# A change to a kernel

A Trainium2 kernel in Tile. Each change is traced through the code before it is run; then its result is given, and at the end why.

## The inputs

From the reference program:

~~~python
D_MODEL = 1024
BATCH = 1
SEQ = 1024
DEPTH = 1
GRID_W = 64
CTX_LEN = 256
N_FOURIER_GROUPS = 4
FOURIER_GROUP_W = 128
FOURIER_W = N_FOURIER_GROUPS * FOURIER_GROUP_W
N_HEADS = 8
QK_NOPE = 64
QK_ROPE = 32
HEAD_QK = QK_NOPE + QK_ROPE
V_DIM = 64
Q_LORA = 256
KV_LORA = 128
MLA_W = N_HEADS * V_DIM
N_BRANCH = 2
D_FF = 4 * D_MODEL
D_IN = FOURIER_W + Q_LORA + KV_LORA + QK_ROPE + N_BRANCH * D_MODEL
ROPE_THETA = 10000.0
Q_BLOCK = 128
EPS = 1e-6
kernel_name = "hybrid_fourier_mla_dit_block"
_drawn_inputs = setup_inputs
def setup_inputs(seed: int = 0) -> dict:
    key = jax.random.key(seed)
    ks = jax.random.split(key, 24)
    D, L = D_MODEL, DEPTH
    def w(k, shape, fan_in, mult=1.0):
        return jax.random.normal(k, shape, jnp.float32) * (mult * fan_in ** -0.5)
    def gain(k, shape):
        return 1.0 + 0.05 * jax.random.normal(k, shape, jnp.float32)
    return {
        "x": jax.random.normal(ks[0], (BATCH, SEQ, D), jnp.float32),
        "c": jax.random.normal(ks[1], (BATCH, D), jnp.float32),
        "ctx": jax.random.normal(ks[2], (BATCH, CTX_LEN, D), jnp.float32),
        "c_ctx": jax.random.normal(ks[3], (D,), jnp.float32),
        "ada_w": w(ks[4], (L, D, 6 * D), D, 0.5),
        "ada_b": 0.02 * jax.random.normal(ks[5], (L, 6 * D), jnp.float32),
        "norm1_g": gain(ks[6], (L, D)),
        "norm2_g": gain(ks[7], (L, D)),
        "w_in": w(ks[8], (L, D, D_IN), D),
        "b_gate": 0.02 * jax.random.normal(ks[9], (L, N_BRANCH * D), jnp.float32),
        "w_fourier": w(ks[10], (L, FOURIER_W, D), FOURIER_W),
        "q_norm_g": gain(ks[11], (L, Q_LORA)),
        "w_qb": w(ks[12], (L, Q_LORA, N_HEADS * HEAD_QK), Q_LORA),
        "kv_norm_g": gain(ks[13], (L, KV_LORA)),
        "w_kvb": w(ks[14], (L, KV_LORA, N_HEADS * (QK_NOPE + V_DIM)), KV_LORA),
        "q_gain": gain(ks[15], (L, HEAD_QK)),
        "k_gain": gain(ks[16], (L, HEAD_QK)),
        "w_mla_o": w(ks[17], (L, MLA_W, D), MLA_W),
        "w_out": w(ks[18], (L, D, D), D),
        "w_up": w(ks[19], (L, D, D_FF), D),
        "w_down": w(ks[20], (L, D_FF, D), D_FF),
    }
def setup_inputs(seed=0):
    import zlib
    import numpy as np
    out = dict(_drawn_inputs(seed))
    spreads = {}
    factors = {'ctx': 8.0,
     'c_ctx': 6.662,
     'norm1_g': 7.972,
     'b_gate': 23.109,
     'q_norm_g': 8.0,
     'w_qb': 3.945,
     'kv_norm_g': 8.0,
     'q_gain': 8.0,
     'k_gain': 8.0,
     'norm2_g': 4.965}
    for name, (base, spread) in spreads.items():
        noise = np.random.default_rng([zlib.crc32(name.encode()), seed]).standard_normal(out[name].shape)
        drawn = base * np.exp(spread * noise) if base else spread * noise
        out[name] = __import__('jax').numpy.asarray(drawn.astype(out[name].dtype))
    for name, factor in factors.items():
        out[name] = (out[name] * factor).astype(out[name].dtype)
    return out
~~~

## The kernel

This version passes the check below. Parts that the changes do not touch are left out, as marked.

~~~python
import math
from contextlib import ExitStack, nullcontext
import concourse.bass as bass
import concourse.tile as tile
from concourse import mybir
from concourse._compat import with_exitstack
from concourse.masks import make_identity
F32 = mybir.dt.float32
F32R = mybir.dt.float32r
F16 = mybir.dt.float16
BF16 = mybir.dt.bfloat16
I32 = mybir.dt.int32
AF = mybir.ActivationFunctionType
ALU = mybir.AluOpType
AX = mybir.AxisListType
P = 128
T = 1024
HF = 512
NC_ = 256
KB = 8
NH = 8
EPS = 1e-6
ADAB, N1G, N2G, BG, QNG, KVNG, QG, KG, KN = 0, 48, 56, 64, 80, 82, 83, 84, 85
LN_PS = 14.0 * math.log(2.0)
@with_exitstack
def hybrid_layer_kernel(ctx, tc, xT, ctxT, cvec, cctx, adaw, smalls, w_in4, w_in, w_qb, w_kvk, w_kvv, w_fo, w_f64,
                        w_mo, w_out, w_up, w_dn, tab, cch, sch, cpos, spos, alt, out):
    nc = tc.nc
    cst = ctx.enter_context(tc.tile_pool(name="cst", bufs=1))
    heap = ctx.enter_context(tc.tile_pool(name="heap", bufs=1))
    ps = ctx.enter_context(tc.tile_pool(name="ps", bufs=1, space=bass.MemoryType.PSUM))
    dp = ctx.enter_context(tc.tile_pool(name="dp", bufs=1, space=bass.MemoryType.DRAM))
    cnt = [0]
    def nm(s):
        cnt[0] += 1
        return f"{s}{cnt[0]}"
    def U(shape=(P, HF), dt=F32):
        return heap.tile(list(shape), dt, name=nm("u"), tag="u", bufs=58)
    def Tm(shape=(P, HF), dt=F32):
        return heap.tile(list(shape), dt, name=nm("t"), tag="t", bufs=8)
    def AB(shape, dt=F32):
        return heap.tile(list(shape), dt, name=nm("ab"), tag="ab", bufs=5)
    PB = {"p0": 2, "p1": 2, "p2": 2, "p4": 2}
    CYC = ["p0", "p1", "p2", "p4"]
    cyc = [0]
    def PS(tag=None, shape=(P, HF)):
        if tag is None:
            tag = CYC[cyc[0] % 4]
            cyc[0] += 1
        return ps.tile(list(shape), F32, name=nm("ps"), tag=tag, bufs=PB[tag])
    def D(shape, dt=F32):
        return dp.tile(list(shape), dt, name=nm("d"))
    def f32(ap):
        return ap.bitcast(F32)
    def mm(o, l, r, start, stop):
        return nc.tensor.matmul(o, lhsT=l, rhs=r, start=start, stop=stop)
    def mm3(o, trip, start=True, stop=True):
        n = len(trip)
        m0 = None
        for i, (lh, ll, rh, rl) in enumerate(trip):
            m = mm(o, lh, rh, start and i == 0, False)
            m0 = m0 or m
            mm(o, lh, rl, False, False)
            mm(o, ll, rh, False, stop and i == n - 1)
        return m0.ins
    def tt(o, a, b, op, eng=None):
        (eng or nc.vector).tensor_tensor(out=o, in0=a, in1=b, op=op)
    def stt(o, a, s, b, op0, op1):
        nc.vector.scalar_tensor_tensor(out=o, in0=a, scalar=s, in1=b, op0=op0, op1=op1)
    def act(o, i, f, **k):
        nc.scalar.activation(out=o, in_=i, func=f, **k)
    def split(src, h, l, eng=None):
        act(h, src, AF.Copy)
        tt(l, src, f32(h), ALU.subtract, eng)
    def wsplit(src, rows=P, cols=T, eng=None):
        raw = heap.tile([rows, cols], F32, name=nm("wr"), tag="wr", bufs=2)
        nc.sync.dma_start(out=raw, in_=src)
        h = heap.tile([rows, cols], F32R, name=nm("wh"), tag="wh", bufs=3)
        l = heap.tile([rows, cols], F32R, name=nm("wl"), tag="wl", bufs=3)
        split(raw, h, l, eng)
        return h, l
    def rchain(pin, inv, rows, n, mk):
        v = mk((rows, n))
        nc.vector.tensor_scalar(out=v, in0=pin, scalar1=inv, scalar2=EPS, op0=ALU.mult, op1=ALU.add)
        y = mk((rows, n))
        act(y, v, AF.Abs_reciprocal_sqrt)
        s = mk((rows, n))
        act(s, y, AF.Square)
        stt(v, v, -0.5, s, ALU.mult, ALU.mult)
        stt(s, v, 1.5, y, ALU.add, ALU.mult)
        return s
    sm = cst.tile([P, 86], F32, name="sm")
    nc.sync.dma_start(out=sm, in_=smalls)
    ones = cst.tile([P, P], F32, name="ones")
    nc.vector.memset(ones, 1.0)
    onesr = cst.tile([P, P], F32R, name="onesr")
    act(onesr, ones, AF.Copy)
    ident = cst.tile([P, P], F32, name="ident")
    make_identity(nc, ident)
    adam = cst.tile([P, 48], F32, name="adam")
    adac = cst.tile([P, 16], F32, name="adac")
    ax = cst.tile([P, 8], F32, name="ax")
    ac = cst.tile([P, 8], F32, name="ac")
    ax2 = cst.tile([P, 8], F32, name="ax2")
    g1h = cst.tile([P, 8], F32, name="g1h")
    bg2 = cst.tile([P, 16], F32, name="bg2")
    nc.vector.tensor_scalar_mul(out=bg2, in0=sm[:, BG:BG + 16], scalar1=0.5)
    qgs = cst.tile([P, 1], F32, name="qgs")
    nc.vector.tensor_scalar_mul(out=qgs, in0=sm[:, QG:QG + 1], scalar1=96.0 ** -0.5)
    lnps = cst.tile([P, 1], F32, name="lnps")
    nc.vector.memset(lnps, LN_PS)
    selq = cst.tile([P, 15], F32, name="selq")
    nc.vector.memset(selq, 0.0)
    nc.vector.memset(selq[:, 7:8], 1.0)
    selk = cst.tile([P, 14], F32, name="selk")
# ... lines 116 to 118 left out
    def ada(sil, blk, col, mk="wr"):
        bias = sm[:, ADAB + blk:ADAB + blk + 1]
        if mk == "u":
            for i in range(2):
                raw = U()
                nc.sync.dma_start(out=raw, in_=adaw[blk][:, i * HF:(i + 1) * HF])
                junk = Tm((P, HF), BF16)
                nc.vector.tensor_tensor_reduce(out=junk, in0=raw, in1=sil[i], scale=1.0,
                                               scalar=col if i else bias, op0=ALU.mult, op1=ALU.add, accum_out=col)
            return
        raw = AB((P, T)) if mk == "ab" else heap.tile([P, T], F32, name=nm("wr"), tag="wr", bufs=2)
        nc.sync.dma_start(out=raw, in_=adaw[blk])
        junk = Tm((P, T), BF16)
        nc.vector.tensor_tensor_reduce(out=junk, in0=raw, in1=sil, scale=1.0, scalar=bias,
                                       op0=ALU.mult, op1=ALU.add, accum_out=col)
    def stats_mm(o, sqs):
        for i, s in enumerate(sqs):
            mm(o, ones, s, i == 0, i == len(sqs) - 1)
    def modul(xk, a, R, b, h, l, n=HF, pool=False):
        t = Tm((P, n))
        stt(t, xk, a, R, ALU.mult, ALU.mult)
        if pool:
            act(t, t, AF.Identity, bias=b)
            split(t, h, l, nc.gpsimd)
            return
        act(h, t, AF.Identity, bias=b)
        stt(l, t, b, f32(h), ALU.add, ALU.subtract)
    gate_d = [[D([P, HF]) for _ in range(2)] for _ in range(16)]
    wq_d = [[D([96, HF]) for _ in range(2)] for _ in range(NH)]
    CN = [HF, HF, NC_]
    CO = [0, HF, T]
    wk_d = [D([P, T + NC_]) for _ in range(4)]
    kro_d = D([32, T + NC_])
    rq_d = [D([8, HF]) for _ in range(2)]
    rk_d = D([8, T + NC_])
    p_d = [D([P, 514]) for _ in range(2)] + [D([4, 514])]
    q_d = [D([P, HF]) for _ in range(2)]
    events = []
    def at(t, fn):
        cnt[0] += 1
        events.append((t, cnt[0], fn))
    def advance(t):
        while True:
            e = min((e for e in events if e[0] <= t), default=None)
            if e is None:
                return
            events.remove(e)
            e[2]()
    MANUAL = {mybir.EngineType.PE, mybir.EngineType.SP, mybir.EngineType.DVE, mybir.EngineType.Activation,
              mybir.EngineType.Pool}
    rows = [U((1, HF)) for _ in range(4)]
    sil = heap.tile([P, T], F32, name="sil", tag="sil", bufs=1)
    silc = U(), U()
    xs = [[U() for _ in range(KB)] for _ in range(2)]
    hxh = [[None, None] for _ in range(KB)]
    hxl = [[None, None] for _ in range(KB)]
    wk8 = [None] * KB
    R01 = [None, None]
    acc4 = [[None] * 4 for _ in range(2)]
    def silu_rows():
        for i in range(4):
            nc.sync.dma_start(out=rows[i], in_=(cvec, cctx)[i // 2][:, i % 2 * HF:(i % 2 + 1) * HF])
    def silu_of(i):
        p = PS(("p0", "p1")[i // 2])
        mm(p, ones[0:1, :], rows[i], True, True)
        act(sil[:, i * HF:(i + 1) * HF] if i < 2 else silc[i - 2], p, AF.Silu)
    def stat_plan(half, ts):
        x = {}
        def sq(j):
            x[j] = [Tm(), Tm()]
            for i in range(2):
                act(x[j][i], xs[half][2 * j + i], AF.Square)
        def mms(j):
            if j == 0:
                x["p"] = PS("p2")
            mm(x["p"], ones, x[j][0], j == 0, j == 3)
        def c1():
            x["v"], x["y"], x["s"] = U(), U(), U()
            nc.vector.tensor_scalar(out=x["v"], in0=x["p"], scalar1=1.0 / T, scalar2=EPS, op0=ALU.mult, op1=ALU.add)
        def c2():
            act(x["y"], x["v"], AF.Abs_reciprocal_sqrt)
            act(x["s"], x["y"], AF.Square)
        def c3():
            stt(x["v"], x["v"], -0.5, x["s"], ALU.mult, ALU.mult)
            stt(x["s"], x["v"], 1.5, x["y"], ALU.add, ALU.mult)
            R01[half] = x["s"]
        for j in range(4):
            at(ts[j], lambda j=j: sq(j))
            at(ts[j] + 1.2, lambda j=j: tt(x[j][0], x[j][0], x[j][1], ALU.add))
            at(ts[j] + 1.9, lambda j=j: mms(j))
        at(ts[3] + 2.6, c1)
        at(ts[3] + 3.3, c2)
        at(ts[3] + 4.9, c3)
    def ada_plan(k, t):
        raw = {}
        def load(i):
            raw[i] = AB((P, T))
            nc.sync.dma_start(out=raw[i], in_=adaw[8 - 8 * i + k])
        def red(i):
            blk = 8 - 8 * i + k
            junk = Tm((P, T), BF16)
            nc.vector.tensor_tensor_reduce(out=junk, in0=raw[i], in1=sil, scale=1.0,
                                           scalar=sm[:, ADAB + blk:ADAB + blk + 1], op0=ALU.mult, op1=ALU.add,
                                           accum_out=adam[:, blk:blk + 1])
            if i == 0:
                stt(ax[:, k:k + 1], adam[:, 8 + k:9 + k], 1.0, sm[:, N1G + k:N1G + k + 1], ALU.add, ALU.mult)
        for i in range(2):
            at(t + 1.46 * i - DL, lambda i=i: load(i))
            at(t + 1.46 * (i + 1), lambda i=i: red(i))
    wpair = [None]
    def w_plan(k, t):
        x = {}
        def load():
            x["r"] = Tm()
            nc.sync.dma_start(out=x["r"], in_=w_in4[k])
        def high():
            if k < 6:
                if k % 2 == 0:
                    wpair[0] = (heap.tile([P, 2, HF], F32R, name=nm("wh"), tag="wh", bufs=3),
                                heap.tile([P, 2, HF], F32R, name=nm("wl"), tag="wl", bufs=3))
                wk8[k] = wpair[0][0][:, k % 2], wpair[0][1][:, k % 2]
            else:
                wk8[k] = U(dt=F32R), U(dt=F32R)
            act(wk8[k][0], x["r"], AF.Copy)
        at(t - DL, load)
        at(t + 0.8, high)
        at(t + 1.5, lambda: tt(wk8[k][1], x["r"], f32(wk8[k][0]), ALU.subtract, nc.gpsimd))
    def hx_plan(k, half, t, tm):
        x = {}
        def scale():
            x["t"] = Tm()
            stt(x["t"], xs[half][k], ax[:, k:k + 1], R01[half], ALU.mult, ALU.mult)
        def high():
            hxh[k][half], hxl[k][half] = U(dt=F32R), U(dt=F32R)
            act(x["t"], x["t"], AF.Identity, bias=adam[:, k:k + 1])
            act(hxh[k][half], x["t"], AF.Copy)
        def low():
            tt(hxl[k][half], x["t"], f32(hxh[k][half]), ALU.subtract, nc.gpsimd if half else nc.vector)
        def prod():
            wh, wl = wk8[k]
            for b, tag in enumerate(("p0", "p1", "p2", "p4")):
                if k == 0:
                    acc4[half][b] = PS(tag)
                mm3(acc4[half][b], [(wh[:, b * P:(b + 1) * P], wl[:, b * P:(b + 1) * P], hxh[k][half],
                                     hxl[k][half])], k == 0, k == KB - 1)
        at(t, scale)
        at(t + 0.7, high)
        at(t + 2, low)
        at(tm, prod)
    DL = 3.5
    at(-1, silu_rows)
    for i in range(4):
        at(2.6 + 0.9 * i, lambda i=i: silu_of(i))
    for half, base in ((0, 2.6), (1, 12.2)):
        for k in range(KB):
            at(base + 0.73 * k - DL, lambda half=half, k=k: nc.sync.dma_start(
                out=xs[half][k], in_=xT[k][:, half * HF:(half + 1) * HF]))
        stat_plan(half, [base + 1.46 * (j + 1) + 0.6 for j in range(4)])
    for k in range(KB):
        t = 8.5 if k == 0 else 18 + 3.64 * (k - 1)
        ada_plan(k, t)
        w_plan(k, t + 2.9)
        for half in range(2):
            ta = 14.6 if k == 0 and half == 0 else 21.7 + 5.1 * max(k - 1, 0) + 2.5 * half - (0.5 if k == 0 else 0)
            hx_plan(k, half, ta, ta + 3)
    with tc.manual_schedule(engines=MANUAL):
        advance(1000)
    def wlist(w):
        return [w[0][:, k * P:(k + 1) * P] for k in range(KB)], [w[1][:, k * P:(k + 1) * P] for k in range(KB)]
    def blk_mm(o, w, ah, al):
        wh, wl = w if isinstance(w[0], list) else wlist(w)
        mm3(o, [(wh[k], wl[k], ah[k], al[k]) for k in range(len(ah))])
    hx_h = [[hxh[k][hf] for k in range(KB)] for hf in range(2)]
    hx_l = [[hxl[k][hf] for k in range(KB)] for hf in range(2)]
    kvl_h, kvl_l = [None] * 3, [None] * 3
    ql_h = [[None] * 2, [None] * 2]
    ql_l = [[None] * 2, [None] * 2]
    krsq = [None] * 3
    def copy_out(pt, n, mk):
        raw = mk((P, n))
        act(raw, pt[:, :n], AF.Copy)
        return raw
    def kv_evac(raw, c):
        n = CN[c]
        sq = Tm((P, n))
        act(sq, raw, AF.Square)
        pst = PS("p0")
        mm(pst[:, :n], ones, sq, True, True)
        R = rchain(pst[:, :n], 1.0 / P, P, n, Tm)
        stt(raw, raw, sm[:, KVNG:KVNG + 1], R, ALU.mult, ALU.mult)
        kvl_h[c], kvl_l[c] = U((P, n), F32R), U((P, n), F32R)
        split(raw, kvl_h[c], kvl_l[c])
    def kr_evac(pt, c):
        n = CN[c]
        sq = U((P, n))
        act(sq[64:96], pt[64:96, :n], AF.Square)
        krsq[c] = sq
        o = Tm((P, n))
        if c < 2:
            t2 = Tm((P, n))
            tb = Tm()
            nc.sync.dma_start(out=tb, in_=tab[:, c * HF:(c + 1) * HF])
            stt(o[64:96], pt[64:96, :n], sm[64:96, KG:KG + 1], tb[64:96], ALU.mult, ALU.mult)
            stt(t2[64:96], pt[96:128, :n], sm[96:128, KG:KG + 1], tb[96:128], ALU.mult, ALU.mult)
            tt(o[64:96], o[64:96], t2[64:96], ALU.add)
        else:
            nc.vector.tensor_scalar_mul(out=o[64:96], in0=pt[64:96, :n], scalar1=sm[64:96, KG:KG + 1])
        nc.sync.dma_start(out=kro_d[:, CO[c]:CO[c] + n], in_=o[64:96])
    def ql_evac(pts, c):
        raws, sqs = pts, []
        for raw in raws:
            sq = Tm()
            act(sq, raw, AF.Square)
            sqs.append(sq)
        pst = PS("p0")
        stats_mm(pst, sqs)
        R = rchain(pst, 1.0 / 256, P, HF, Tm)
        for i in range(2):
            stt(raws[i], raws[i], sm[:, QNG + i:QNG + i + 1], R, ALU.mult, ALU.mult)
            ql_h[c][i], ql_l[c][i] = U(dt=F32R), U(dt=F32R)
            split(raws[i], ql_h[c][i], ql_l[c][i])
    kvr = [copy_out(acc4[c][0], HF, U) for c in range(2)]
    for c in range(2):
        kr_evac(acc4[c][1], c)
    qlr = [[copy_out(p, HF, U) for p in acc4[c][2:4]] for c in range(2)]
    for c in range(2):
        kv_evac(kvr[c], c)
        ql_evac(qlr[c], c)
    ccht = cst.tile([P, 65], F32, name="ccht")
    nc.sync.dma_start(out=ccht, in_=cch)
    scht = cst.tile([P, 64], F32, name="scht")
    nc.sync.dma_start(out=scht, in_=sch)
    Ah, Al = AB((P, 4, 260), F32R), AB((P, 4, 260), F32R)
    Bh, Bl = AB((P, 4, 256), F32R), AB((P, 4, 256), F32R)
    a5 = U((1, 2, 260), F32R)
    gcyc = [0]
    def gtag():
        gcyc[0] += 1
        return ("p0", "p1")[gcyc[0] % 2]
    def f_group(g):
        w = wsplit(w_in[4 + g])
        pts = []
        for hf in (1, 0):
            p = PS(gtag())
            blk_mm(p, w, hx_h[hf], hx_l[hf])
            pts.append(p)
            if hf == 1:
                f1 = Tm()
                act(f1, p, AF.Copy)
        p0 = pts[1]
        fe, fo = Tm(), Tm()
        act(fe[:, 0:1], p0[:, 0:1], AF.Copy)
        nc.gpsimd.memset(fo[:, 0:1], 0.0)
        tt(fe[:, 1:], p0[:, 1:], f1[:, 1:], ALU.add)
        tt(fo[:, 1:], p0[:, 1:], f1[:, 1:], ALU.subtract)
        pa, pb = PS("p2"), PS("p2")
        pav = pa[:, 0:260].rearrange("p (n c) -> p n c", c=65)
        pbv = pb[:, 0:256].rearrange("p (n c) -> p n c", c=64)
        p5 = PS("p1")
        mm(p5[0:1, 0:65], f1[:, 0:1], ccht, True, True)
        for n in range(4):
            mm(pav[:, n], fe[:, n * P:(n + 1) * P], ccht, True, True)
            mm(pbv[:, n], fo[:, n * P:(n + 1) * P], scht, True, True)
        for o, i in ((Ah[:, :, g * 64:(g + 1) * 64], pav[:, :, 0:64]), (Ah[:, :, 256 + g:257 + g], pav[:, :, 64:65]),
                     (Bh[:, :, g * 64:(g + 1) * 64], pbv),
                     (a5[:, 0, g * 64:(g + 1) * 64], p5[0:1, 0:64]), (a5[:, 0, 256 + g:257 + g], p5[0:1, 64:65])):
            act(o, i, AF.Copy)
        for o, i, h in ((Al[:, :, g * 64:(g + 1) * 64], pav[:, :, 0:64], Ah[:, :, g * 64:(g + 1) * 64]),
                        (Al[:, :, 256 + g:257 + g], pav[:, :, 64:65], Ah[:, :, 256 + g:257 + g]),
                        (Bl[:, :, g * 64:(g + 1) * 64], pbv, Bh[:, :, g * 64:(g + 1) * 64]),
                        (a5[:, 1, g * 64:(g + 1) * 64], p5[0:1, 0:64], a5[:, 0, g * 64:(g + 1) * 64]),
                        (a5[:, 1, 256 + g:257 + g], p5[0:1, 64:65], a5[:, 0, 256 + g:257 + g])):
            tt(o, i, f32(h), ALU.subtract)
    def gate(i, after=(None, None)):
        w = wsplit(w_in[8 + i])
        for hf in range(2):
            p = PS("p4")
            with (tc.issue_after(after[hf]) if after[hf] is not None else nullcontext()):
                blk_mm(p, w, hx_h[hf], hx_l[hf])
            g = heap.tile([P, HF], F32, name=nm("g"), tag="g", bufs=1)
            act(g, p, AF.Tanh, scale=0.5, bias=bg2[:, i:i + 1])
            nc.sync.dma_start(out=gate_d[i][hf], in_=g)
    def dft_c():
        th, tl = [], []
        for n in range(4):
            raw = Tm((P, 514))
            nc.sync.dma_start(out=raw, in_=cpos[n])
            h, l = U((P, 514), F32R), U((P, 514), F32R)
            split(raw, h, l)
            th.append(h)
            tl.append(l)
        raw = Tm((1, 514))
        nc.sync.dma_start(out=raw, in_=alt)
        ar = Tm((1, 514), F32R)
        act(ar, raw, AF.Copy)
        for m, (lo, hi) in enumerate(((0, 128), (128, 256), (256, 260))):
            M = hi - lo
            s = Tm((M, 514))
            for c0, c1 in ((0, 258), (258, 514)):
                p = PS("p2")
                o = p[0:M, 0:c1 - c0]
                mm3(o, [(Ah[:, n, lo:hi], Al[:, n, lo:hi], th[n][:, c0:c1], tl[n][:, c0:c1]) for n in range(4)],
                    True, False)
                mm(o, a5[:, 0, lo:hi], ar[:, c0:c1], False, False)
                mm(o, a5[:, 1, lo:hi], ar[:, c0:c1], False, True)
                act(s[:, c0:c1], o, AF.Copy)
            nc.sync.dma_start(out=p_d[m], in_=s)
    def dft_s():
        th, tl = [], []
        for n in range(4):
            raw = Tm()
            nc.sync.dma_start(out=raw, in_=spos[n])
            h, l = U((P, HF), F32R), U((P, HF), F32R)
            split(raw, h, l)
            th.append(h)
            tl.append(l)
        for m in range(2):
            p = PS("p2")
            mm3(p, [(Bh[:, n, m * P:(m + 1) * P], Bl[:, n, m * P:(m + 1) * P], th[n], tl[n]) for n in range(4)])
            s = Tm()
            act(s, p, AF.Copy)
            nc.sync.dma_start(out=q_d[m], in_=s)
    def context():
        for k in range(KB):
            ada(silc, 8 + k, adac[:, 8 + k:9 + k], "u")
            stt(ac[:, k:k + 1], adac[:, 8 + k:9 + k], 1.0, sm[:, N1G + k:N1G + k + 1], ALU.add, ALU.mult)
            ada(silc, k, adac[:, k:k + 1], "u")
            yield
        cr = []
        pst = PS("p0")
        for j in range(4):
            c = U((P, 2, NC_))
            for i in range(2):
                nc.sync.dma_start(out=c[:, i], in_=ctxT[2 * j + i])
            cr.append(c)
            sq = Tm((P, 2, NC_))
            act(sq, c, AF.Square)
            for i in range(2):
                mm(pst[:, :NC_], ones, sq[:, i], j == 0 and i == 0, j == 3 and i == 1)
        R = rchain(pst[:, :NC_], 1.0 / T, P, NC_, Tm)
        yield
        hch, hcl = [], []
        for j in range(4):
            h, l = U((P, 2, NC_), F32R), U((P, 2, NC_), F32R)
            for i in range(2):
                k = 2 * j + i
                modul(cr[j][:, i], ac[:, k:k + 1], R, adac[:, k:k + 1], h[:, i], l[:, i], NC_)
                hch.append(h[:, i])
                hcl.append(l[:, i])
        for b, ev in ((0, kv_evac), (1, kr_evac)):
            w = wsplit(w_in[b])
            p = PS("p2")
            blk_mm(p[:, :NC_], w, hch, hcl)
            ev(copy_out(p, NC_, Tm) if ev is kv_evac else p, 2)
            yield
    VT = [None] * 5
    inv8 = cst.tile([P, 8], F32, name="inv8")
    def kv_prep():
# ... lines 477 to 480 left out
        s8 = cst.tile([P, 8], F32, name="s8")
        nc.vector.tensor_reduce(out=s8, in_=sq.rearrange("p (h d) -> p h d", d=64), op=ALU.add, axis=AX.X)
        p8 = PS("p0")
        mm(p8[:, 0:8], ones, s8, True, True)
        nc.vector.tensor_scalar(out=s8, in0=p8[:, 0:8], scalar1=float(P), scalar2=1e-30, op0=ALU.mult, op1=ALU.max)
        act(s8, s8, AF.Sqrt)
        nc.vector.tensor_single_scalar(out=inv8.bitcast(I32), in_=s8.bitcast(I32), scalar=0x7F800000,
# ... lines 488 to 491 left out
        tt(wv.rearrange("p (h d) -> p h d", d=64), wv.rearrange("p (h d) -> p h d", d=64),
           s8.unsqueeze(2).broadcast_to([P, 8, 64]), ALU.mult)
        wvh, wvl = U(dt=F32R), U(dt=F32R)
        split(wv, wvh, wvl)
        wk = Tm()
        nc.sync.dma_start(out=wk, in_=w_kvk)
        wkh, wkl = U(dt=F32R), U(dt=F32R)
        split(wk, wkh, wkl)
        yield
        for j in range(5):
            VT[j] = AB((P, 2, 8, 129), F16)
            nc.gpsimd.memset(VT[j][:, :, :, 64:65], 1.0)
            for i in range(2):
                tb = 2 * j + i
                c, o = tb // 4, (tb % 4) * P
                p = PS("p2")
                mm3(p, [(kvl_h[c][:, o:o + P], kvl_l[c][:, o:o + P], wvh, wvl),])
                pv = p.rearrange("p (h d) -> p h d", d=64)
                act(VT[j][:, i, :, 0:64], pv, AF.Copy)
                tt(VT[j][:, i, :, 65:129], pv, VT[j][:, i, :, 0:64], ALU.subtract)
            yield
        for c in range(3):
            n = CN[c]
            pst = PS("p0")
            mm(pst[0:8, :n], ones[64:96, 0:8], krsq[c][64:96, :], True, False)
            for pr in range(4):
                p = PS("p2")
                mm3(p[:, :n], [(wkh[:, pr * P:(pr + 1) * P], wkl[:, pr * P:(pr + 1) * P], kvl_h[c], kvl_l[c])])
                sq = Tm((P, n))
                act(sq, p[:, :n], AF.Square)
                mm(pst[0:8, :n], selk[:, 6 - 2 * pr:14 - 2 * pr], sq, False, pr == 3)
                w = Tm((P, n))
                act(w, p[:, :n], AF.Copy, scale=sm[:, KN:KN + 1])
                nc.sync.dma_start(out=wk_d[pr][:, CO[c]:CO[c] + n], in_=w)
                if pr % 2 == 1:
                    yield
            r = rchain(pst[0:8, :n], 1.0 / 96, 8, n, Tm)
            nc.sync.dma_start(out=rk_d[:, CO[c]:CO[c] + n], in_=r)
    qmarks = []
    def q_weights():
        wqh, wql = [], []
        for i in range(4):
            raw = U()
            nc.sync.dma_start(out=raw, in_=w_qb[i])
            h, l = U(dt=F32R), U(dt=F32R)
            split(raw, h, l)
            wqh.append(h)
            wql.append(l)
        q_w.extend([wqh, wql])
    def q_prep():
        start, one, stat, fin = q_chunk(0, "p0")
        start()
        for h in range(NH):
            qmarks.append(one(h))
            stat(h)
            yield
        fin()
    q_w = []
    def q_chunk(c, tag):
        x = {}
        def start():
            x["s"] = PS(tag)
            x["t"] = U()
            nc.sync.dma_start(out=x["t"], in_=tab[:, c * HF:(c + 1) * HF])
        def one(h):
            wqh, wql = q_w
            tb = x["t"]
            p = PS("p2")
            trip = []
            for kb in range(2):
                o = (h % 2) * 256 + kb * P
                trip.append((wqh[h // 2][:, o:o + P], wql[h // 2][:, o:o + P], ql_h[c][kb], ql_l[c][kb]))
            m = mm3(p, trip)
            sq = x[h] = Tm()
            act(sq[0:96], p[0:96], AF.Square)
            w = Tm()
            stt(w[0:96], p[0:96], qgs[0:96], tb[0:96], ALU.mult, ALU.mult)
            t2 = Tm()
            stt(t2[64:96], p[96:128], qgs[96:128], tb[96:128], ALU.mult, ALU.mult)
            tt(w[64:96], w[64:96], t2[64:96], ALU.add, nc.gpsimd)
            nc.sync.dma_start(out=wq_d[h][c], in_=w[0:96])
            return m
        def stat(h):
            mm(x["s"][0:8], selq[0:96, 7 - h:15 - h], x[h][0:96], h == 0, h == NH - 1)
        def fin():
            r = rchain(x["s"][0:8], 1.0 / 96, 8, HF, Tm)
            nc.sync.dma_start(out=rq_d[c], in_=r)
        return start, one, stat, fin
    def ada_rest(b0, b1):
        for blk in range(b0, b1):
            col = adam[:, blk:blk + 1]
            if blk % 3 == 0:
                pr = cst.tile([P, 2], F32, name="pr", bufs=2)
                for i in range(2):
                    raw = U()
                    nc.sync.dma_start(out=raw, in_=adaw[blk][:, i * HF:(i + 1) * HF])
                    tt(raw, raw, sil[:, i * HF:(i + 1) * HF], ALU.mult, nc.gpsimd)
                    act(raw, raw, AF.Copy, accum_out=pr[:, i:i + 1])
                stt(col, pr[:, 0:1], sm[:, ADAB + blk:ADAB + blk + 1], pr[:, 1:2], ALU.add, ALU.add)
            else:
                ada([sil[:, i * HF:(i + 1) * HF] for i in range(2)], blk, col, "u")
            yield
    cx = context()
    for g in range(4):
        f_group(g)
        next(cx)
        next(cx)
    for _ in cx:
        pass
    ag = ada_rest(16, 40)
    dft_c()
    for _ in range(4):
        next(ag)
    dft_s()
    for i, _ in enumerate(kv_prep()):
        next(ag, None)
        if i == 6:
            q_weights()
    khs = [[U((97, CN[c]), F32R) for c in range(3)] for _ in range(2)]
    kls = [[U((108, 514), F32R) for c in range(3)] for _ in range(2)]
    for a in range(2):
        for c in range(3):
            for o in range(0, CN[c], P):
                tt(khs[a][c][96:97, o:o + P], ones[96:97, :], ones[96:97, :], ALU.mult, nc.gpsimd)
    qhs = [[None, None] for _ in range(NH)]
    qls = [[None, None] for _ in range(NH)]
    nid = cst.tile([P, P], F32, name="nid")
    nc.vector.tensor_scalar_mul(out=nid, in0=ident, scalar1=-1.0)
    def hat(w, r, h, l, ts):
        at(ts[0], lambda: tt(w(), w(), r(), ALU.mult, nc.gpsimd))
        at(ts[1], lambda: act(h(), w(), AF.Copy))
        at(ts[2], lambda: tt(l(), w(), f32(h()), ALU.subtract))
    def khats(h, t0):
        b = h % 2
        x = {}
        def load(c):
            n = CN[c]
            if c == 0:
                x["r"] = heap.tile([P, T], F32, name=nm("sil"), tag="sil", bufs=1)
                nc.sync.dma_start(out=x["r"][0:96], in_=rk_d[h:h + 1, 0:T].broadcast_to([96, T]))
            x[c] = U((96, 2, n) if c == 2 else (96, 1, n))
            nc.sync.dma_start(out=x[c][0:64, 0], in_=wk_d[h // 2][b * 64:b * 64 + 64, CO[c]:CO[c] + n])
            nc.sync.dma_start(out=x[c][64:96, 0], in_=kro_d[:, CO[c]:CO[c] + n])
            if c == 2:
                nc.sync.dma_start(out=x[c][:, 1], in_=rk_d[h:h + 1, T:].broadcast_to([96, n]))
        for c in range(3):
            n = CN[c]
            at(t0 - 4 + 0.5 * c, lambda c=c: load(c))
            hat(lambda c=c: x[c][:, 0],
                lambda c=c: x[2][:, 1] if c == 2 else x["r"][0:96, c * HF:(c + 1) * HF],
                lambda c=c: khs[b][c][0:96], lambda c=c, n=n: kls[b][c][0:96, 0:n],
                (t0 - 1.5 + c, t0 + 0.5 + 0.7 * c, t0 + 1.5 + 0.7 * c))
    def qhats(h, c, ts):
        x = {}
        def load():
            x["w"], x["r"] = U((96, HF)), U((96, HF))
            nc.sync.dma_start(out=x["w"], in_=wq_d[h][c])
            nc.sync.dma_start(out=x["r"], in_=rq_d[c][h:h + 1, :].broadcast_to([96, HF]))
        def mk():
            qhs[h][c] = U((97, HF), F32R)
            qls[h][c] = U((96, HF), F32R)
        at(ts[0], load)
        at(ts[2], mk)
        hat(lambda: x["w"], lambda: x["r"], lambda: qhs[h][c][0:96], lambda: qls[h][c], ts[1:])
    def smax(h, c, ts):
        kh = khs[h % 2]
        x = {}
        def part(i):
            qb, kc = i // 3, i % 3
            n = CN[kc]
            if i == 0:
                x["mx"] = cst.tile([P, 4, 3], F32, name="mx", bufs=2)
            p = PS("p0")
            mm(p[:, :n], qhs[h][c][0:96, qb * P:(qb + 1) * P], kh[kc][0:96], True, True)
            nc.vector.reduce_max(out=x["mx"][:, qb, kc:kc + 1], in_=p[:, :n], axis=AX.X)
        def diag():
            m4 = cst.tile([P, 4], F32, name="m4", bufs=2)
            nc.vector.reduce_max(out=m4, in_=x["mx"], axis=AX.X)
            x["dg"] = Tm((P, 4, P), F32R)
            tt(x["dg"], nid.unsqueeze(1).broadcast_to([P, 4, P]), m4.unsqueeze(2).broadcast_to([P, 4, P]), ALU.mult)
        def rows():
            x["p"] = PS("p0")
            mm(x["p"], onesr, x["dg"].rearrange("p a b -> p (a b)"), True, True)
        for i in range(12):
            at(ts[i], lambda i=i: part(i))
        at(ts[11] + 0.05, diag)
        at(ts[12], rows)
        at(ts[12] + 0.3, lambda: act(qhs[h][c][96:97, :], x["p"][96:97, :], AF.Copy))
    Ph, Pl, Qh, Ql = [], [], [], []
    def fmap_prep(t0):
        for i, (src, n, hs, ls) in enumerate(((p_d[0], 514, Ph, Pl), (p_d[1], 514, Ph, Pl), (q_d[0], HF, Qh, Ql),
                                              (q_d[1], HF, Qh, Ql))):
            x = {}
            def load(x=x, src=src, n=n):
                x["r"] = Tm((P, n))
                nc.sync.dma_start(out=x["r"], in_=src)
            def high(x=x, hs=hs, ls=ls, n=n):
                hs.append(U((P, n), F32R))
                ls.append(U((P, n), F32R))
                act(hs[-1], x["r"], AF.Copy)
            at(t0 + 2 * i, load)
            at(t0 + 2 * i + 3, high)
            at(t0 + 2 * i + 4, lambda x=x, hs=hs, ls=ls, i=i: tt(ls[i % 2], x["r"], f32(hs[i % 2]), ALU.subtract))
    P4 = kls[0][2]
    W4 = kls[0][0:2]
    def stack(src, n, lo, o, t):
        x = {}
        def load():
            x["r"], x["a"] = Tm((4, n)), Tm((108, n))
            nc.sync.dma_start(out=x["r"], in_=src)
            for i in range(3):
                if i != lo:
                    nc.sync.dma_start(out=x["a"][96 + 4 * i:100 + 4 * i], in_=src)
        def high():
            x["h"] = Tm((4, n), F32R)
            act(x["h"], x["r"], AF.Copy)
# ... lines 708 to 712 left out
    for i in range(3):
        src = w_f64[:, i * HF:(i + 1) * HF] if i < 2 else p_d[2]
        stack(src, HF if i < 2 else 514, 2 if i < 2 else 1, W4[i] if i < 2 else P4, 20.3 + 40 * i)
    att = [None, None]
    at_d = [[D([P, HF]) for _ in range(2)] for _ in range(4)]
# ... lines 718 to 720 left out
    NS = len(steps)
    pps = {}
    pvs = {}
    HB = 3
    NB, NQ = 6, 2
    PB_, QI = -23, 1.6
    QL = 14
    QS = 1.5
    GS, GE = PB_, 134
    FS, FE = 136, 186
    FP = 121
    def score(n):
# ... lines 733 to 740 left out
        pp = heap.tile([P, 2, HF], F16, name=nm("pp"), tag="pp", bufs=5)
        act(pp[:, 0], p, AF.Exp, bias=lnps)
        act(p32, p, AF.Exp, bias=lnps)
        pps[n] = pp
        at(n + 1.1, lambda: tt(pp[:, 1], p32, pp[:, 0], ALU.subtract, nc.vector if n % 3 == 0 else nc.gpsimd))
    def weigh(n, low):
        if not 0 <= n < NS:
            return
        h, c, kb = steps[n]
        pp = pps.pop(n) if low else pps[n]
        if kb == 0 and not low:
            pvs[h, c] = [PS("p2", (P, 2, 256)) for _ in range(2)]
        for qb in range(4):
            o_ = pvs[h, c][qb // 2][:, qb % 2]
            v = VT[kb // 2][:, kb % 2, h]
            if low:
                mm(o_[:, 0:65], pp[:, 1, qb * P:(qb + 1) * P], v[:, 0:65], False, kb == 9 and qb % 2 == 1)
            else:
                mm(o_[:, 0:129], pp[:, 0, qb * P:(qb + 1) * P], v, kb == 0 and qb % 2 == 0, False)
        if not (low and kb == 9):
            return
        pv = pvs.pop((h, c))
        if h % 2 == 0:
            att[c] = U((P, 4, P))
        for j in range(2):
            rs = cst.tile([P, 2, 1], F32, name="rs", bufs=2)
# ... lines 767 to 775 left out
    def att_tr(cb, c, t):
        p = PS("p0")
        for qb in range(4):
            nc.tensor.transpose(out=p[:, qb * P:(qb + 1) * P], in_=att[c][:, qb, :], identity=ident)
        if cb == 3:
            attTh[cb][c], attTl[cb][c] = U(dt=F32R), U(dt=F32R)
            split(p, attTh[cb][c], attTl[cb][c])
            return
        o = Tm()
        at(t + 0.35, lambda: nc.vector.tensor_copy(out=o, in_=p))
        at(t + 1, lambda: nc.sync.dma_start(out=at_d[cb][c], in_=o))
    def staged_split(raw, h, l, ts):
        for i in range(2):
            sl = slice(i * HF, (i + 1) * HF)
            at(ts[i], lambda sl=sl: act(h()[:, sl], raw()[:, sl], AF.Copy))
            at(ts[2 + i], lambda sl=sl: tt(l()[:, sl], raw()[:, sl], f32(h()[:, sl]), ALU.subtract))
    def gates_plan(ids):
        seq = [(i, hf) for i in ids[:-2] for hf in range(2)] + [(i, hf) for hf in range(2) for i in ids[-2:]]
        npc = KB * len(seq)
        def tp(p):
            return GS + (p + 0.5) * (GE - GS) / npc
        ws, acc = {}, {}
        for i in ids:
            t = tp(KB * seq.index((i, 0)))
            x = ws[i] = {}
            def load(i=i, x=x):
                x["r"] = heap.tile([P, T], F32, name=nm("wr"), tag="wr", bufs=2)
                nc.sync.dma_start(out=x["r"], in_=w_in[8 + i])
            def mk(x=x):
                x["h"] = heap.tile([P, T], F32R, name=nm("wh"), tag="wh", bufs=3)
                x["l"] = heap.tile([P, T], F32R, name=nm("wl"), tag="wl", bufs=3)
# ... lines 807 to 809 left out
        def piece(n, k):
            i, hf = seq[n]
            if k == 0:
                acc[n] = PS("p4")
            ks = slice(k * P, (k + 1) * P)
            mm3(acc[n], [(ws[i]["h"][:, ks], ws[i]["l"][:, ks], hx_h[hf][k], hx_l[hf][k])], k == 0, k == KB - 1)
        def done(n, t):
            i, hf = seq[n]
            g = heap.tile([P, HF], F32, name=nm("g"), tag="g", bufs=1)
            act(g, acc.pop(n), AF.Tanh, scale=0.5, bias=bg2[:, i:i + 1])
            at(t + 1, lambda: nc.sync.dma_start(out=gate_d[i][hf], in_=g))
# ... lines 821 to 826 left out
    def fmap_plan():
        def tp(p):
            return FS + (p + 0.5) * (FE - FS) / 64
        wf = [{} for _ in range(4)]
        for dp_ in range(4):
            t = tp(16 * dp_)
            x = wf[dp_]
            def load(dp_=dp_, x=x):
                x["r"] = heap.tile([P, 2, HF], F32, name=nm("wr"), tag="wr", bufs=2)
                nc.sync.dma_start(out=x["r"], in_=w_fo[dp_].rearrange("p (a c) -> p a c", a=2))
            def mk(x=x):
                x["h"] = heap.tile([P, 2, HF], F32R, name=nm("wh"), tag="wh", bufs=3)
                x["l"] = heap.tile([P, 2, HF], F32R, name=nm("wl"), tag="wl", bufs=3)
            def comb(i, x=x):
                x[i] = Tm()
                tt(x[i], x["r"][:, 0], x["r"][:, 1], (ALU.add, ALU.subtract)[i], nc.gpsimd)
# ... lines 843 to 855 left out
            def comb():
                tt(yf[0], us[:, 0:512], pvv, ALU.subtract)
                tt(yf[1][:, 1:], us[:, 1:512], vs[:, 1:], ALU.add, nc.gpsimd)
                nc.vector.tensor_copy(out=yf[1][:, 0:1], in_=us[:, 512:513])
# ... lines 860 to 888 left out
    def at_load(cb, c, t):
        x = {}
        def load():
            x["r"] = U()
            nc.sync.dma_start(out=x["r"], in_=at_d[cb][c])
        def high():
            attTh[cb][c], attTl[cb][c] = U(dt=F32R), U(dt=F32R)
            act(attTh[cb][c], x["r"], AF.Copy)
        at(t, load)
        at(t + 4, high)
        at(t + 5, lambda: tt(attTl[cb][c], x["r"], f32(attTh[cb][c]), ALU.subtract))
    for h in range(NH):
        t0 = 20 * (h - 1)
        qhats(h, 0, [t0 + t for t in ((-6.5, -4, -3, -2) if h else (-6.5, -2, 0, 1))])
        khats(h, t0)
        qhats(h, 1, [t0 + t for t in ((6, 9, 10, 11) if h else (QL, QL + 3, QL + 4, QL + 5))])
        for c in range(2):
            ts = [t0 + 3.6 + 9 * c + 0.75 * i if h or not c else QS + 0.5 * i for i in range(12)]
            smax(h, c, ts + [ts[-1] + (2.1 if h or not c else 1.2)])
    fmap_prep(FP)
    gates_plan(list(range(NB + NQ, 16)))
# ... lines 910 to 945 left out
    advance(PB_)
    with tc.manual_schedule(engines={mybir.EngineType.PE}):
        advance(FE + 30)
    yh = [[None, None] for _ in range(KB)]
    yl = [[None, None] for _ in range(KB)]
    for d in range(KB):
        if d % 2 == 0:
            wo = wsplit(w_mo[d // 2])
        w0 = (d % 2) * 512
        for c in range(2):
            tf = yfs[d][c]
            ta = Tm()
            nc.sync.dma_start(out=ta, in_=gate_d[8 + d][c])
            pa = PS()
            mm3(pa, [(wo[0][:, w0 + kb * P:w0 + (kb + 1) * P], wo[1][:, w0 + kb * P:w0 + (kb + 1) * P],
                      attTh[kb][c], attTl[kb][c]) for kb in range(4)])
            stt(ta, ta, 1.0, pa, ALU.add, ALU.mult)
            tt(tf, tf, ta, ALU.add)
            yh[d][c], yl[d][c] = U(dt=F32R), U(dt=F32R)
            split(tf, yh[d][c], yl[d][c])
# ... lines 966 to 969 left out
    def out_proj(c):
        ss = AB((P, HF))
        for d in range(KB):
            w = wsplit(w_out[d])
            p = PS()
            blk_mm(p, w, [yh[k][c] for k in range(KB)], [yl[k][c] for k in range(KB)])
            xr = Tm()
            late[0] = nc.sync.dma_start(out=xr, in_=xT[d][:, c * HF:(c + 1) * HF]).ins
            x1[d][c] = U()
            stt(x1[d][c], p, g1h[:, d:d + 1], xr, ALU.mult, ALU.add)
            if d == 0:
                act(ss, x1[d][c], AF.Square)
            else:
                sq = Tm()
                act(sq, x1[d][c], AF.Square)
                tt(ss, ss, sq, ALU.add, nc.gpsimd if d < 6 else nc.vector)
        pst = PS()
        mm(pst, ones, ss, True, True)
        R = rchain(pst, 1.0 / T, P, HF, lambda s: AB(s))
        return R
    def h2_make(c, R):
        for k in range(KB):
            h, l = U(dt=F32R), U(dt=F32R)
            modul(x1[k][c], ax2[:, k:k + 1], R, adam[:, 24 + k:25 + k], h, l)
            h2h[c][k], h2l[c][k] = h, l
    for c in range(2):
        R = out_proj(c)
        h2_make(c, R)
    sil = heap.tile([P, T], F32, name="sil2", tag="sil", bufs=1)
    with tc.issue_after(late[0]):
        nc.sync.dma_start(out=sil, in_=cvec.broadcast_to([P, T]))
    act(sil, sil, AF.Silu)
    for _ in ada_rest(40, 48):
        pass
    CH = 4
    for f0 in range(0, 32, CH):
        hh = [[None, None] for _ in range(CH)]
        hl = [None] * CH
        for f in range(CH):
            w = wsplit(w_up[f0 + f])
            hl[f] = AB((P, 2, HF), F32R)
            for c in range(2):
# ... lines 1012 to 1019 left out
        for dq in range(4):
            w = wsplit(w_dn[f0 // CH * 4 + dq])
            for dd in range(2):
                d = 2 * dq + dd
# ... lines 1024 to 1031 left out
def _layout(i):
# ... lines 1033 to 1044 left out
    def cols(v):
        return v.reshape(-1, 128).T
    def gcol(g):
        return np.concatenate([g, g[64:][rot]]).reshape(128, 1)
    o["smalls"] = np.concatenate([
        cols(a["ada_b"][0]), cols(a["norm1_g"][0]), cols(a["norm2_g"][0]), cols(a["b_gate"][0]),
        cols(a["q_norm_g"][0]), cols(a["kv_norm_g"][0]), gcol(a["q_gain"][0]), gcol(a["k_gain"][0]),
        np.concatenate([a["k_gain"][0][:64]] * 2).reshape(128, 1)], axis=1)
    w = a["w_in"][0]
    kr = w[:, 896:928]
    blocks = [w[:, 768:896], np.concatenate([np.zeros((1024, 64), f), kr, kr[:, rot]], axis=1), w[:, 512:640],
              w[:, 640:768]] + [w[:, 128 * g:128 * g + 128] for g in range(4)] + \
             [w[:, 928 + 128 * g:1056 + 128 * g] for g in range(16)]
    def tiles(bl):
        return np.stack([b.reshape(-1, 128, b.shape[1]).transpose(1, 0, 2).reshape(128, -1) for b in bl])
    o["w_in"] = tiles(blocks)
    o["w_in4"] = o["w_in"][:4].reshape(4, 128, 8, 128).transpose(2, 1, 0, 3).reshape(8, 128, 512)
    q = a["w_qb"][0].reshape(256, 8, 96)
    q = np.concatenate([q, q[:, :, 64:][:, :, rot]], axis=2)
# ... lines 1064 to 1081 left out
    col = np.tile(np.arange(64, dtype=f), 16)
# ... lines 1083 to 1087 left out
    s = 1.0 / math.sqrt(1024 * 128)
    o["cch"] = (np.cos(2 * np.pi * ((c[:, None] * np.arange(65)) % 128) / 128) * s).astype(f)
    o["sch"] = (np.sin(2 * np.pi * ((c[:, None] * np.arange(64)) % 128) / 128) * s).astype(f)
    n = np.arange(512)
    cp = np.zeros((512, 514))
# ... lines 1093 to 1099 left out
_NAMES = ["xT", "ctxT", "cvec", "cctx", "adaw", "smalls", "w_in4", "w_in", "w_qb", "w_kvk", "w_kvv", "w_fo", "w_f64", "w_mo",
          "w_out", "w_up", "w_dn", "tab", "cch", "sch", "cpos", "spos", "alt"]
def kernel(**inputs):
    import numpy as _np
# ... lines 1104 to 1110 left out
    for name in _NAMES:
        a = laid[name]
        arrays[f"in_{name}_dram"] = a
        args.append(nc.dram_tensor(f"in_{name}_dram", a.shape, _mybir.dt.from_np(a.dtype), kind="ExternalInput").ap())
    args.append(nc.dram_tensor("out_0_dram", (8, 128, 1024), _mybir.dt.float32, kind="ExternalOutput").ap())
    with _tile.TileContext(nc) as tc:
        hybrid_layer_kernel(tc, *args)
    r = _run(nc, [arrays], core_ids=[0])
# ... lines 1119 to 1123 left out
~~~

## The check

Each version is built for the chip and then run in the instruction-level simulator with its race detector on. The run must end, and the outputs must be finite and agree with the reference within bounds. A version can fail by a data race, a semaphore race, a deadlock, NaN or inf, wrong values, a read of memory that it has not written, or a refusal by the build. The simulator fills memory that was never written with NaN and refuses most reads of bytes that still belong to an earlier tile. Tile gives a tile its slot at its first write; tiles of one tag take their slots in the order in which the code first writes them, while other ready work may be reordered; a deadlock over slots is found when the kernel is built.

## Change 1, to the kernel above

~~~diff
--- before.py
+++ after.py
@@ -226,11 +226,12 @@
             at(t + 1.46 * i - DL, lambda i=i: load(i))
             at(t + 1.46 * (i + 1), lambda i=i: red(i))
     wpair = [None]
+    lastw = [None]
     def w_plan(k, t):
         x = {}
         def load():
             x["r"] = Tm()
-            nc.sync.dma_start(out=x["r"], in_=w_in4[k])
+            lastw[0] = nc.sync.dma_start(out=x["r"], in_=w_in4[k]).ins
         def high():
             if k < 6:
                 if k % 2 == 0:
@@ -266,20 +267,21 @@
         at(t + 2, low)
         at(tm, prod)
     DL = 3.5
+    X0, XK, X1 = 21.9, 4.8, 1.5
     at(-1, silu_rows)
-    for i in range(4):
+    for i in range(2):
         at(2.6 + 0.9 * i, lambda i=i: silu_of(i))
-    for half, base in ((0, 2.6), (1, 12.2)):
+    for half, base in ((0, 4), (1, 9.9)):
         for k in range(KB):
             at(base + 0.73 * k - DL, lambda half=half, k=k: nc.sync.dma_start(
                 out=xs[half][k], in_=xT[k][:, half * HF:(half + 1) * HF]))
         stat_plan(half, [base + 1.46 * (j + 1) + 0.6 for j in range(4)])
     for k in range(KB):
-        t = 8.5 if k == 0 else 18 + 3.64 * (k - 1)
+        t = 15.7 + 3.64 * k
         ada_plan(k, t)
         w_plan(k, t + 2.9)
         for half in range(2):
-            ta = 14.6 if k == 0 and half == 0 else 21.7 + 5.1 * max(k - 1, 0) + 2.5 * half - (0.5 if k == 0 else 0)
+            ta = X0 + XK * k + X1 * half
             hx_plan(k, half, ta, ta + 3)
     with tc.manual_schedule(engines=MANUAL):
         advance(1000)
@@ -345,9 +347,10 @@
         kv_evac(kvr[c], c)
         ql_evac(qlr[c], c)
     ccht = cst.tile([P, 65], F32, name="ccht")
-    nc.sync.dma_start(out=ccht, in_=cch)
     scht = cst.tile([P, 64], F32, name="scht")
-    nc.sync.dma_start(out=scht, in_=sch)
+    with tc.issue_after(lastw[0]):
+        nc.sync.dma_start(out=ccht, in_=cch)
+        nc.sync.dma_start(out=scht, in_=sch)
     Ah, Al = AB((P, 4, 260), F32R), AB((P, 4, 260), F32R)
     Bh, Bl = AB((P, 4, 256), F32R), AB((P, 4, 256), F32R)
     a5 = U((1, 2, 260), F32R)
@@ -356,7 +359,8 @@
         gcyc[0] += 1
         return ("p0", "p1")[gcyc[0] % 2]
     def f_group(g):
-        w = wsplit(w_in[4 + g])
+        with (tc.issue_after(lastw[0]) if g == 0 else nullcontext()):
+            w = wsplit(w_in[4 + g])
         pts = []
         for hf in (1, 0):
             p = PS(gtag())
@@ -591,6 +595,8 @@
             else:
                 ada([sil[:, i * HF:(i + 1) * HF] for i in range(2)], blk, col, "u")
             yield
+    for i in (2, 3):
+        silu_of(i)
     cx = context()
     for g in range(4):
         f_group(g)
~~~

### Trace

1. The hunks, in order:
   - (a) `lastw[0]` records the instruction of each `w_in4[k]` load on SP. The "t" tile is unchanged.
   - (b) `X0, XK, X1 = 21.9, 4.8, 1.5`. Only `silu_of(0)` and `silu_of(1)` stay in the timed list. The stat bases become 4 and 9.9.
   - (c) `t = 15.7 + 3.64 * k` and `ta = X0 + XK * k + X1 * half`. This retimes tags "ab", "t", "u", "wh", "wl" and all four PSUM tags.
   - (d) The `ccht` and `scht` loads sit inside `issue_after(lastw[0])`.
   - (e) `wsplit` of `f_group(0)` sits inside the same block; it touches tags "wr", "wh" and "wl".
   - (f) `silu_of(2)` and `silu_of(3)` run just before `cx = context()`. They touch two "p1" banks, `rows[2..3]` and `silc`.

2. Events fire in time order, and the five engines follow that order. A producer must therefore fire before its consumer, or the consumer reads an unset Python name or unwritten bytes. First the statistics. The loads of `xs[0][k]` fire at 0.5 + 0.73k. `sq(j)` fires at 6.06, 7.52, 8.98 and 10.44, and reads k = 2j and 2j+1. For j=0 the loads are at 0.5 and 1.23; for j=3 the last is at 5.61. In half 1 the loads run from 6.4 to 11.51 and `sq` fires at 11.96, 13.42, 14.88 and 16.34. Each `sq` follows its loads.

3. Is `R01[half]` set before `scale`? `c3` fires at ts[3]+4.9, which is 15.34 for half 0 and 21.24 for half 1. The first `scale` fires at 21.9 (half 0) and 23.4 (half 1). Both are set; half 1 has a margin of about 2.2.

4. Are `ax[:, k]` and `adam[:, k]` written in time? `red(0)` writes block 8+k and then `ax` at 17.16+3.64k. `red(1)` writes block k at 18.62+3.64k. `scale` reads `ax` at 21.9+4.8k, and `high` reads `adam` at 22.6+4.8k. For k=0 that is 17.16 before 21.9; k=3 gives 28.08 before 36.3; k=7 gives 42.64 before 55.5. The gap only grows. `red` also reads `sil`, whose halves are written at 2.6 and 3.5, ahead of 17.16. `rows` are loaded at -1.

5. Is `wk8[k]` ready for `prod`? Its load fires at 15.1+3.64k, `high` at 19.4+3.64k, and the subtraction at 20.1+3.64k. `prod` fires at 24.9+4.8k (+1.5 for half 1). For k=0, 20.1 precedes 24.9; for k=7, 45.58 precedes 58.5. Within one `hx_plan` the order is scale, high, low at +2, prod at +3. `prod` with k=0 creates `acc4[half]`, and no later k of that half fires sooner.

6. Could a tag run short so that a write waits on a reader issued later? That could be a deadlock at build.
   - "ab", 5 slots: loads fire at 12.2, 13.66, 15.84, 17.3, 19.48 and so on, and reads 4.96 later (17.16, 18.62, 20.8). At 15.84 three are live; at 17.3 the first has gone, so three again.
   - "t", 8 slots: a stat pair lives 1.9 with a step of 1.46, so at most two pairs, four tiles. The half overlap at 11.96 finds only one tile left from half 0's last pair. At 16.34 the pairs plus the k=0 weight tile make five, and the junk at 17.16 stays under eight. In mid-stream a weight tile lives 5.0 with a step of 3.64 (two live), hx tiles live 2.0 with a spacing of 1.5 (two), and there is one junk: five.
   - "wh"/"wl", 3 slots: k=0..5 take three pair tiles and k=6,7 use "u". `f_group(0)` takes the next slot after the products of k=0,1.
   Every needed release is issued ahead of the write that needs it.

7. "u", 58 slots, in the timed region: rows 4, xs 16, stat 6, hx 32 and wk8 4 make 62 tiles in all, but xs tiles free at each `scale`, and rows 0,1 free by 3.5. At the start of hx, 2 rows, 16 xs and 2 R are held; at the end, 32 hx, at most 4 wk8 and 2 rows, at most 38. Afterwards come kvr 2, krsq 2, qlr 4, kvl 4 and ql 8. With 32 hx and 2 rows that is 54 even with nothing of these freed, and the wk8 and R tiles have all their readers in the finished list. The late `silc` pair brings 56 at most, under 58; `kvr` and `qlr` also have their final reads before it.

8. PSUM tags, two slots each. `silu_of(0)` and `(1)` use "p0" and are read by ACT at once. Stat uses both "p2" slots, last read by `c1` at 13.04 and 18.94. The accumulators begin at 24.9. "p1" and "p4" are empty until then. Each `PS` tile is a whole 2 KiB bank (512 fp32). Could the interleaved groups clear one another? `start` is set only at k=0 for each accumulator, and the Trainium skill's page on PSUM limits that clear to the written bank, so the eight banks stay separate.

9. The moved `silu_of(2)` and `(3)` take "p1" after `acc4[c][1]`. Are those banks still awaiting a reader that comes later? `kr_evac(acc4[c][1], c)` reads them in a loop that stands earlier in the code, and Tile orders reuse behind those reads. `rows[2..3]` are never rewritten in between; their slots remain held until the late matmul reads them. `f_group(0)` then takes "p1" again once ACT has read each silu bank.

10. Who reads `silc` before it is written? The only printed readers are `ada(silc, ...)` in `context()`, a generator first advanced by `next(cx)`, after the new loop. The `U()` handles made early occupy no slot before the ACT write. The operands are unchanged: a one-partition matmul and an ACT read from PSUM into SBUF.

11. Does `issue_after` close a cycle? `lastw[0]` is, after `advance(1000)`, the k=7 load (fires at 40.58), so it is not None. Its queue is SP; the added edges hold the `cch`, `sch` and first `wsplit` loads, all later in code. That k=7 load waits on a "t" slot, whose releases are within the timed list, and stands behind the SP loads ahead of it in that list. The ACT, Pool or DVE work in `split` is on other engines and gets no edge. Edges that all point backward in code close no cycle among themselves, slot waits apart. Data ordering for `ccht`, `scht` and the raw weights still comes from Tile's own tracking. `nullcontext` is imported.

12. Left-out lines (116-118, `kv_prep`, `score`, `weigh`, `run`, `tail` and the layout) are untouched by the diff and not guessed at.

13. Weighing: retimed readers stay behind producers, all tags stay within their slots, and the new edges point backward. The riskiest access is the late "p1" write by `silu_of(2)`, closed by the earlier `kr_evac(acc4[c][1], c)`; next is `R01[1]`, closed by `c3` at 21.24. The forecast is that this version should pass.

Verdict before the run: it passes the check (chance of passing: 90 in 100).

### Result

The version passed the check.

## Why change 1 passed

A near version deadlocked:

~~~text
DeadlockException: Deadlock detected!
Tile ps364_550 (needed by I-551, InstMatmult from kernel.py::56) is waiting for a slot of tag 'p1' of pool 'ps' (bufs=2); all of that tag's slots are held by ps306_332, ps312_353.
Tile wr578_1390 (needed by I-1391, InstDMACopy from kernel.py::77) is waiting for a slot of tag 'wr' of pool 'heap' (bufs=2); all of that tag's slots are held by wr496_1073, wr523_1193.
Tile wh497_1075 (needed by I-1077, InstActivation from kernel.py::71) is waiting for a slot of tag 'wh' of pool 'heap' (bufs=3); all of that tag's slots are held by wh339_444, wh443_835, wh470_955.
[cut]
~~~

From that version to this one:

~~~diff
--- before.py
+++ after.py
@@ -270,6 +270,6 @@
     X0, XK, X1 = 21.9, 4.8, 1.5
     at(-1, silu_rows)
-    for i in range(4):
-        at((2.6, 3.5, 43, 45)[i], lambda i=i: silu_of(i))
+    for i in range(2):
+        at(2.6 + 0.9 * i, lambda i=i: silu_of(i))
     for half, base in ((0, 4), (1, 9.9)):
         for k in range(KB):
@@ -596,4 +596,6 @@
                 ada([sil[:, i * HF:(i + 1) * HF] for i in range(2)], blk, col, "u")
             yield
+    for i in (2, 3):
+        silu_of(i)
     cx = context()
     for g in range(4):
~~~

The place most easily broken is where `silu_of(2)` and `silu_of(3)` take their "p1" banks. `PB` gives "p1" two slots, and `acc4[half][1]` for both halves takes a "p1" slot at `k == 0` in `prod`, fired at 24.9 and 26.4. Those accumulators stay live through all of k and are read only by `kr_evac(acc4[c][1], c)`, which stands after `advance(1000)`.

The near version fired `silu_of(2)` and `silu_of(3)` at 43 and 45, inside that span. `PS(("p0", "p1")[i // 2])` then asks for a third "p1" slot from a manually ordered PE stream, ahead of matmuls (up to 24.9+4.8·7 = 58.5, and 60 for half 1) that must finish the accumulators before `kr_evac` can release them. PE order against slot order closes the cycle. The message fits: `ps364_550` waits for 'p1', both slots held by `ps306_332` and `ps312_353`; these are likely the two `acc4[half][1]` tiles. The "wr" and "wh" lines are likely followers.

Here the loop `for i in (2, 3):` stands after both `kr_evac` calls and before `cx = context()`, whose `ada(silc, ...)` reads `silc`.

On a chip. No chip run of this version is shown, and a pass in the simulator leaves that open.

The trace in hindsight. Steps 8 to 10 decided it: step 9 names the "p1" reuse and the line that frees it, and step 10 the only printed reader of `silc`. Step 5's "`prod` fires at 24.9+4.8k" recounts correctly. Step 7's "54 even with nothing of these freed" recounts correctly for the tiles it lists: 32+2+2+2+4+4+8 is 54. The 4 `wk8` and 2 R tiles are outside that sum, and with those 6 held it would be 60, over 58; their readers do stand earlier in the code, as the step says, so they free. False in step 6: at 16.34 "the pairs plus the k=0 weight tile make five"; the second tile of the pair from 14.88 has its last read at 16.08, so four are live, and the bound of eight holds all the more. Loose in step 1(e): "the same block" is a second `issue_after(lastw[0])`, opened in `f_group`. The pass settles the doubts over slots and `issue_after`. No step rested on left-out lines.

To carry over. When a PSUM allocation is moved within a manually ordered PE stream, count its tag's slots against accumulators whose evacuation stands after that stream; if those hold all the slots, one cure is to place it, with its readers, ahead of the accumulators, another to place it after the evacuation and before its first reader.
